# A change to a kernel

A Trainium2 kernel in raw Bass. Each change is traced through the code before it is run; then its result is given, and at the end why.

## The inputs

From the reference program:

~~~python
D_MODEL = 1024
BATCH = 1
SEQ = 128
DEPTH = 2
DEC_BATCH = 1
DEC_SEQ = 128
PAST_LEN = 128
GRID_W = 64
N_EVEN = (DEPTH + 1) // 2
N_ODD = DEPTH // 2
N_DIR = 2
HY_W = D_MODEL // 2
HY_ORDER = 2
HY_BANDS = 16
HY_EMB = 1 + 2 * HY_BANDS
HY_FF = 64
ML_W = D_MODEL // 2
ML_HEADS = 4
ML_HD = ML_W // ML_HEADS
ML_CHUNK = 64
EVEN_IN = 3 * HY_W + 4 * ML_W + N_DIR * 2 * ML_HEADS
ATT_HEADS = 16
ATT_HD = D_MODEL // ATT_HEADS
ATT_KV = 4
ATT_G = ATT_HEADS // ATT_KV
WINDOW = 128
QBLOCK = 128
ROPE_BASE = 10000.0
ODD_IN = (ATT_HEADS + 2 * ATT_KV) * ATT_HD
D_FF = 2816
N_EXPERTS = 8
TOP_K = 2
EPS = 1e-6
NEG = -1e30
kernel_name = "hyena_mlstm_swa_moe_diffusion_step"
~~~

The reference program's inputs, by name, type and shape:

~~~text
x_prompt: float32 [1, 128, 1024]
x_sample: float32 [1, 128, 1024]
state_C: float32 [1, 1, 2, 4, 128, 128]
state_n: float32 [1, 1, 2, 4, 128]
state_m: float32 [1, 1, 2, 4]
cache_k: float32 [1, 1, 4, 128, 64]
cache_v: float32 [1, 1, 4, 128, 64]
c: float32 [1, 1024]
c_ctx: float32 [1024]
norm1_g: float32 [2, 1024]
norm2_g: float32 [2, 1024]
w_ada: float32 [2, 1024, 6144]
b_ada: float32 [2, 6144]
ev_w_in: float32 [1, 1024, 3600]
ev_conv: float32 [1, 3, 1536]
hy_w1: float32 [1, 33, 64]
hy_b1: float32 [1, 64]
hy_w2: float32 [1, 64, 64]
hy_b2: float32 [1, 64]
hy_w3: float32 [1, 64, 2048]
hy_freq: float32 [1, 2, 64]
hy_d: float32 [1, 2, 512]
ml_b_gate: float32 [1, 2, 2, 4]
ml_norm_g: float32 [1, 4, 128]
ev_w_out: float32 [1, 1024, 1024]
ff_w1: float32 [1, 1024, 2816]
ff_w3: float32 [1, 1024, 2816]
ff_w2: float32 [1, 2816, 1024]
at_w_qkv: float32 [1, 1024, 1536]
at_q_g: float32 [1, 64]
at_k_g: float32 [1, 64]
at_sink: float32 [1, 16]
at_w_out: float32 [1, 1024, 1024]
moe_w_router: float32 [1, 1024, 8]
moe_b_router: float32 [1, 8]
moe_w1: float32 [1, 8, 1024, 2816]
moe_w3: float32 [1, 8, 1024, 2816]
moe_w2: float32 [1, 8, 2816, 1024]
~~~

## The kernel

This version passes the check below. Parts that the changes do not touch are left out, as marked.

~~~python
from contextlib import ExitStack
import concourse.bass as bass
import numpy as np
from concourse import mybir
ALU = mybir.AluOpType
ACT = mybir.ActivationFunctionType
F32 = mybir.dt.float32
F32R = mybir.dt.float32r
I32 = mybir.dt.int32
AX = mybir.AxisListType.X
P = 128
D = 1024
KD = D // P
G = 2
T = 128
HW = 512
# ... lines 17 to 20 left out
NE = 8
QH, KV, AHD = 16, 4, 64
ROWS = 40
TW = 256
# ... lines 25 to 27 left out
NCH = FF // TW
NFW = 3 * NCH
HALFK = KD // 2
PAIRS = NE // 2
# ... lines 32 to 36 left out
def _columns():
    at = 0
    for name, n in (("ident", P), ("eps", 1), ("one", 1), ("pair", 32), ("keep", 2), ("quad", 4), ("head", 4), ("spread", 2 * G * ROWS),
# ... lines 40 to 48 left out
def constants():
# ... lines 50 to 54 left out
    put("ident", np.eye(P))
# ... lines 56 to 91 left out
    j = np.arange(NE)
    put("tri", np.broadcast_to((j[None, :] < j[:, None]).astype(float)[None], (P, NE, NE)).copy())
# ... lines 94 to 107 left out
def trunk(nc, a, o):
    with ExitStack() as ctx:
        ctx.enter_context(nc.allow_non_contiguous_dma(reason="vectors of at most 4 KB into columns"))
        def sb(name, shape, dt=F32):
            return ctx.enter_context(nc.sbuf_tensor(name, shape, dt))
        def sem(name):
            return ctx.enter_context(nc.semaphore(name))
# ... lines 115 to 118 left out
        x_hi = sb("x_hi", [P, KD, G * T], F32R)
        x_lo = sb("x_lo", [P, KD, G * T], F32R)
# ... lines 121 to 127 left out
        condz = sb("condz", [P, KD, 62])
        mask_r = sb("mask_r", [P, 2, P], F32R)
        ident_r = sb("ident_r", [P, P], F32R)
        warmed = sb("warmed", [P, 8])
        adac = sb("adac", [P, P])
        modc = sb("modc", [P, 2, 6, KD, G])
        sca = sb("sca", [P, 4, KD, G])
# ... lines 135 to 144 left out
        nst = sb("nst", [P, 16])
        msm = sb("msm", [P, 96])
        mlx = sb("mlx", [ROWS, 2])
        flag = sb("flag", [1, 1], I32)
        with nc.sbuf_tensor("arena", [P, 16896], F32) as arena:
# ... lines 150 to 158 left out
        x_lo2 = sb("x_lo2", [P, KD, T], F32R)
        sb("arena_3", [P, 12800 - 11264 - D])
        g_hi = sb("g_hi", [P, 2, TW], F32R)
        g_lo = sb("g_lo", [P, 2, TW], F32R)
        xr_lo = sb("xr_lo", [P, G, D], F32R)
        x_hi2 = sb("x_hi2", [P, KD, T], F32R)
        hF = Gb[:, :, :].rearrange("p g n -> p (g n)").rearrange("p (k n) -> p k n", k=KD)
# ... lines 166 to 168 left out
        ident = C("ident")
        crow = arena[0:G * KD, 2048:2048 + P]
# ... lines 171 to 189 left out
        hyhw3 = arena[0:64, 14848:16896]
# ... lines 191 to 226 left out
        ld_k = sem("ld_first_constants")
# ... lines 228 to 235 left out
        ld_h = sem("ld_hyena")
# ... lines 237 to 239 left out
        ld_n = sem("ld_states")
# ... lines 241 to 243 left out
        ld_r = sem("ld_router")
# ... lines 245 to 339 left out
        st_t = sem("selector_turned_taken")
        x_h = sem("input_high_parts")
        x_l = sem("input_low_parts")
        cb = sem("combine_ready")
        cb_t = sem("combine_taken")
        hi_ok = sem("weight_high_parts")
        lo_ok = sem("weight_low_parts")
        used = sem("tile_used")
        ada_used = sem("ada_tile_used")
        h_sa = sem("hidden_silu")
        h_g = sem("hidden_gated")
        h_t = sem("hidden_turned")
        gh_ok = sem("hidden_high_parts")
        gl_ok = sem("hidden_low_parts")
        y_a = sem("ffn_taken_by_act")
        y_d = sem("ffn_taken_by_dve")
# ... lines 356 to 361 stand in the diff
            return [w[:, c0:c0 + n].rearrange("(k p) n -> p k n", p=P)]
        def halves(w, c0, n=512):
            t = columns(w, c0, n)[0]
            return [t[:, 0:HALFK, :], t[:, HALFK:KD, :]]
        base_q, base_v, base_o, base_g = 3 * HW, 3 * HW + 2 * HW, 3 * HW + 3 * HW, 3 * HW + 4 * HW
        NB = 6 * D // 512
        stream, is_ada, IN, AD = [], [], [], []
        def put_ada(m):
            for t in halves(a["w_ada"][m // NB], 512 * (m % NB)):
                AD.append(len(stream))
                stream.append(t)
                is_ada.append(True)
        def put_in(t):
            IN.append(len(stream))
            stream.append(t)
            is_ada.append(False)
# ... lines 378 to 385 stand in the diff
        for i, c0 in enumerate(PAIR_COLUMNS):
            for h, t in enumerate(halves(w_in, c0)):
                put_in(t)
                put_ada(9 + 2 * i + h)
        for m in range(19, 24):
            put_ada(m)
        OUT = []
        for t in halves(a["ev_w_out"][0], 0) + halves(a["ev_w_out"][0], 512):
            OUT.append(len(stream))
            stream.append(t)
            is_ada.append(False)
        FF0 = len(stream)
        late = []
        QKV_BLOCKS = (2, 0, 1)
        for w in QKV_BLOCKS:
            late += halves(a["at_w_qkv"][0], 512 * w)
# ... lines 402 to 405 left out
        NCHE, NFE = NE * NCH, NE * NFW
# ... lines 407 to 429 left out
        def tile_columns(n):
            return 16 * KD if n == IN[0] else 2048
# ... lines 432 to 501 left out
        def _(sp):
# ... lines 503 to 510 left out
            def load(n, kind, c, w1, w3, w2):
                place, filled, _ = raw_slot(n)
                cols_, rows_ = slice(TW * c, TW * c + TW), slice(HALFK * (kind == "B"), HALFK * (kind == "B") + HALFK)
# ... lines 514 to 516 left out
                else:
                    t = place.rearrange("p (k n) -> p k n", k=HALFK)
                    sp.dma_start(t[:, :, 0:TW], w1(rows_, cols_)).then_inc(filled, 16)
                    sp.dma_start(t[:, :, TW:2 * TW], w3(rows_, cols_)).then_inc(filled, 16)
# ... lines 521 to 551 left out
                sp.wait_ge(stored, 16 * 8)
            sp.wait_ge(stored_st, STATE_STORES)
            sp.wait_ge(stored_kv, 32)
            sp.wait_ge(stored, 16 * 4)
        @block.gpsimd
        def _(pool):
            gp = nc.gpsimd
            gp.memset(condz[:], 0.0).then_inc(cond_s, 1)
            gp.dma_start(ada_rows[0:96, :], a["b_ada"].rearrange("l (j p) -> (l j) p", p=P)).then_inc(ld_a, 16)
            gp.dma_start(ada_rows[96:112, :], a["norm1_g"].rearrange("l (k p) -> (l k) p", p=P)).then_inc(ld_a, 16)
            gp.dma_start(ada_rows[112:128, :], a["norm2_g"].rearrange("l (k p) -> (l k) p", p=P)).then_inc(ld_a, 16)
            gp.memset(ones[:], 1.0).then_inc(pz, 1)
            gp.memset(gb[:], 0.0).then_inc(pz, 1)
            gp.memset(m0[:], 0.0).then_inc(pz, 1)
            pool.wait_ge(ada_used, 3)
            gp.dma_start(hyw1[:], a["hy_w1"][0]).then_inc(ld_h, 16)
            gp.dma_start(hyp[:, 0:64], a["hy_w2"][0]).then_inc(ld_h, 16)
# ... lines 569 to 574 stand in the diff
                for g in range(G):
                    r = 32 * d + 4 * g
# ... lines 577 to 588 stand in the diff
                    pool.wait_ge(cv_ok, 2 * w)
                gp.dma_start(convw, a["ev_conv"][0][:, HW * w:HW * w + HW].rearrange("(a w) n -> a w n", a=1)
                             .to_broadcast([P, 3, HW])).then_inc(ld_cw, 16)
                if w == 0:
# ... lines 593 to 598 stand in the diff
            def spread_gates(s):
                for g in range(G):
                    gp.dma_start(Gb[:, g, :], gate_rows[s, g:g + 1, :].to_broadcast([P, D])).then_inc(gb_l, 16)
            pool.wait_ge(gt_w, 16)
            spread_gates(0)
            pool.wait_ge(x_l, inputs_split(2))
            spread_gates(1)
            pool.wait_ge(resid, 2)
            for odd in range(2):
                other = slice(0, 64) if odd else slice(64, 128)
                gp.memset(akT[odd][other], 0.0).then_inc(az, 1)
                gp.memset(ckT[odd][other], 0.0).then_inc(az, 1)
            for d in range(2):
                gp.dma_start(ckd[:, :, d, :], a["cache_k"][0, 0].rearrange("v s n -> s v n")).then_inc(ld_at, 16)
            gp.dma_start(cv.rearrange("p (v n) -> p v n", v=KV), a["cache_v"][0, 0].rearrange("v s n -> s v n")
                         ).then_inc(ld_at, 16)
            gp.dma_start(qkg[:, 0:64], a["at_q_g"].to_broadcast([P, AHD])).then_inc(ld_at, 16)
            gp.dma_start(qkg[:, 64:128], a["at_k_g"].to_broadcast([P, AHD])).then_inc(ld_at, 16)
            gp.dma_start(sinkb, a["at_sink"].to_broadcast([P, QH])).then_inc(ld_at, 16)
            pool.wait_ge(x_l, inputs_split(3))
# ... lines 619 to 628 left out
            pool.wait_ge(cb_t, 4 * (NE - 1))
            last_gate = rw[:, 68:88].rearrange("p (g e) -> p g e", g=G)[:, :, NE:NE + 1]
            for q in range(4):
                g, c = q // 2, slice(512 * (q % 2), 512 * (q % 2) + 512)
                chained(gp.tensor_tensor(stage[:], acc[:, g, c], Gb[:, g, c], ALU.mult))
                chained(gp.tensor_tensor(x[:, g, c], x[:, g, c], stage[:], ALU.add))
                chained(gp.tensor_scalar(acc[:, g, c], Gb[:, g, c], last_gate[:, g, :], None, ALU.mult))
                pool.sem_inc(x_sum, 1)
        @block.scalar
        def _(eng):
# ... lines 639 to 644 left out
            eng.dma_start(crow[0:KD, :], a["c_ctx"].rearrange("(k p) -> k p", p=P)).then_inc(ld_c, 16)
            eng.dma_start(crow[KD:2 * KD, :], a["c"].rearrange("a (k p) -> (a k) p", p=P)).then_inc(ld_c, 16)
            eng.dma_start(cst[:, 0:NFIRST], a["constants"][:, 0:NFIRST]).then_inc(ld_k, 16)
# ... lines 648 to 653 left out
            turned_c = bank[3][:, 0:G * KD].rearrange("p (g k) -> p k g", g=G)
            eng.wait_ge(cond_s, 1)
            sc.copy(condz[:, :, 30:32], turned_c).then_inc(cond_s, 1)
            def high(n):
                high_of(eng, n)
# ... lines 659 to 667 left out
            def norm_root(i):
                if i:
                    warm(ACT.Sqrt)
                if i == 0:
                    eng.wait_ge(ld_x, 32)
                    eng.wait_ge(ld_k, 16)
# ... lines 674 to 681 left out
            def take_turned(s, norm):
                if norm is None:
                    for q in range(4):
                        g, h = q // 2, q % 2
                        eng.wait_ge(turned, 4 * s + q + 1)
                        sc.copy(x_hi[:, 4 * h:4 * h + 4, T * g:T * g + T],
                                bank[4 + q][:, :].rearrange("p (j n) -> p j n", j=4)).then_inc(x_h, 1)
                    return
                l, part = norm % 2, 3 * (norm // 2)
                eng.wait_ge(modc_ok, 1 if norm == 0 else 2)
                n = 2 * MODULATED.index(s)
                for h in range(2):
                    eng.wait_ge(turned, 4 * s + h + 1)
                    for j in range(4):
                        k = 4 * h + j
                        ins = sc.activation(hF[:, k, 0:T], bank[4 + h][:, P * j:P * j + P], ACT.Identity,
                                            bias=modc[:, l, part, k, 0:1], scale=sca[:, norm, k, 0:1])
                    ins.then_inc(hT_a, 1)
                    if s < 5:
                        k4 = slice(4 * h, 4 * h + 4)
                        eng.wait_ge(hT_a, n + h + 1)
                        sc.copy(x_hi[:, k4, 0:T], hF[:, k4, 0:T]).then_inc(x_h, 1)
                        eng.wait_ge(hT_d, n + h + 1)
                        sc.copy(x_hi[:, k4, T:2 * T], hF[:, k4, T:2 * T]).then_inc(x_h, 1)
# ... lines 706 to 712 left out
            def silu(f, c):
                eng.wait_ge(used, n_split(f, at_b(c)))
                for g in range(f[0]):
# ... lines 716 to 718 left out
                    sc.activation(sa[b], up[:, 0:TW], ACT.Silu).then_inc(h_sa, 1)
            def hidden_high(f, c):
                for g in range(f[0]):
                    b, _, turn = unit_at(f, c, g)
                    eng.wait_ge(h_t, n_unit(f, c, g))
                    sc.copy(g_hi[:, b, :], turn[:, 0:TW]).then_inc(gh_ok, 1)
# ... lines 725 to 751 left out
            def pair(t, n, fn):
                high(n + SPL)
                take_pair(t, fn)
                high(n + SPL + 1)
            def block_of(dst, c0):
                return lambda g, b: sc.copy(dst[:, g, c0:c0 + 512], b[:, :])
            def filter_sines(n):
                eng.wait_ge(f_arg, n + 1)
                sc.activation(sinb[0:64, 4 + n, :], sinb[0:64, 3, :], ACT.Sin).then_inc(f_sin, 1)
            def take_spectra(q):
                eng.wait_ge(f_spec, q + 1)
                sc.copy(spec[:, q // 3, q % 3, :], bank[4 + q % 2][:, :]).then_inc(f_spt, 1)
            def weights(q):
                eng.wait_ge(g_colt, 1)
                eng.wait_ge(wt_mm, q + 1)
                d, g = q // 2, q % 2
                for h in range(NH):
                    r = 32 * d + 4 * g + h
                    ins = sc.activation(ST[:, 4 * q + h, :], bank[4 + q % 2][:, P * h:P * h + P], ACT.Exp,
                                        bias=cols[:, 0, r:r + 1])
                ins.then_inc(wt_ok, 1)
# ... lines 773 to 781 stand in the diff
            high(IN[2])
            take_proj(1, two_heads(qT, 0))
            high(IN[3])
            take_proj(2, two_heads(qT, 1))
            eng.wait_ge(f_tap, 1)
            for r in range(2):
                sc.activation(mags[:, r, :], taps[:, 2 * r, :], ACT.Abs)
                sc.activation(magb[:, r, :], taps[:, 2 * r + 1, :], ACT.Abs).then_inc(f_abs, 1)
            eng.wait_ge(g_in, 1)
            link(sc.activation(rowq[:, 2, :], rowq[:, 1, :], ACT.Abs))
            link(sc.activation(rowq[:, 3, :], rowq[:, 2, :], ACT.Exp, scale=-1.0))
            sc.activation(rowq[:, 8, :], rowq[:, 3, :], ACT.Ln, bias=C("one", ROWS)).then_inc(g_f, 1)
            high(IN[4])
            take_proj(3, two_heads(kT, 0))
            high(IN[5])
            take_proj(4, two_heads(kT, 1))
            high(IN[6])
            eng.wait_ge(g_mu, 1)
            sc.activation(rowq[:, 9, :], rowq[:, 6, :], ACT.Exp, bias=m0[:, 0:1], scale=-1.0)
            sc.activation(rowq[:, 10, :], rowq[:, 7, :], ACT.Exp, scale=-1.0)
            sc.activation(rowq[:, 11, :], rowq[:, 5, :], ACT.Exp, bias=mlx[:, 1:2]).then_inc(g_ex, 1)
# ... lines 803 to 830 stand in the diff
                eng.wait_ge(cs_ok, d + 1)
                sc.copy(cout[:, d, :], bank[4 + d][:, :]).then_inc(cs_t, 1)
            sc.copy(sml[:, 240:248], bank[3][:, 288:296]).then_inc(cs_t, 1)
            eng.wait_ge(hs_q, 1)
            sc.activation(sml[:, 40:48], sml[:, 32:40], ACT.Sqrt, bias=C("eps"), scale=1.0 / HD).then_inc(hs_r, 1)
            stage_rows(2)
            high(OUT[0])
            high(OUT[1])
            take_turned(1, None)
            gate_rows_out()
            high(OUT[2])
            high(OUT[3])
            high(FF0)
            high(FF0 + 1)
            eng.wait_ge(cs_t, 3)
            eng.dma_start(o["C"][0, 0].rearrange("d h i j -> i (d h) j"),
# ... lines 847 to 849 left out
            take_turned(2, 2)
            high(FF0 + 2)
            for c in range(NCH):
                chunk(FFN0, c)
            high(QKV0)
            hidden_high(FFN0, NCH - 1)
            high(QKV0 + 1)
            eng.wait_ge(stored_st, STATE_STORES)
            norm_root(2)
            take_turned(3, 1)
            high(QKV0 + 2)
# ... lines 861 to 908 left out
            take_turned(4, None)
            for n in range(AOUT + 3, AOUT + 6):
                high(n)
            eng.wait_ge(stored_kv, 32)
            norm_root(3)
            take_turned(5, 3)
            high(MOE0 + 2)
# ... lines 916 to 930 left out
            def experts(r):
# ... lines 932 to 937 left out
                for t in range(NCHE):
                    e, c = t // NCH, t % NCH
                    chunk(f, t)
                    if c == 3:
                        eng.wait_ge(st_mm, NE * r + e + 1)
                        sc.copy(PselT[e % 2][:], bank[2][:, 0:G * T]).then_inc(st_t, 1)
                    if e % 2 and e < NE - 1 and 6 <= c < 10:
# ... lines 945 to 961 left out
        def _(eng):
# ... lines 963 to 968 left out
            def bc(ap, n):
                return ap.unsqueeze(len(ap.shape)).to_broadcast([*ap.shape, n])
            link(v_.memset(mlx[:], 0.0))
            def low(n0, n1=None):
                for n in range(n0, n0 + 1 if n1 is None else n1):
                    low_of(eng, n)
# ... lines 975 to 1019 left out
            def take_turned(s, norm):
                if norm is None:
                    for q in range(4):
                        g, h = q // 2, q % 2
                        part = slice(4 * h, 4 * h + 4), slice(T * g, T * g + T)
                        eng.wait_ge(x_h, inputs_split(s) - 3 + q)
                        v_.tensor_tensor(x_lo[:, part[0], part[1]], bank[4 + q][:, :].rearrange("p (j n) -> p j n", j=4),
                                         x_hi[:, part[0], part[1]].bitcast(F32), ALU.subtract).then_inc(x_l, 1)
                    return
                l, part = norm % 2, 3 * (norm // 2)
                for h in range(2):
                    eng.wait_ge(turned, 4 * s + 2 + h + 1)
                    if h == 0:
                        eng.wait_ge(modc_ok, 1 if norm == 0 else 2)
                    for j in range(4):
                        k = 4 * h + j
                        ins = v_.tensor_scalar(hF[:, k, T:2 * T], bank[6 + h][:, P * j:P * j + P],
                                               sca[:, norm, k, 1:2], modc[:, l, part, k, 1:2], ALU.mult, ALU.add)
                    ins.then_inc(hT_d, 1)
                    if s < 5:
                        k4 = slice(4 * h, 4 * h + 4)
                        for g in range(G):
                            c = slice(T * g, T * g + T)
                            eng.wait_ge(x_h, inputs_split(s) - 3 + 2 * h + g)
                            v_.tensor_tensor(x_lo[:, k4, c], hF[:, k4, c], x_hi[:, k4, c].bitcast(F32), ALU.subtract
                                             ).then_inc(x_l, 1)
                if s < 5:
                    eng.wait_ge(x_l, inputs_split(s))
            def add_projection(n0, s):
                out = OUT if s == 0 else list(range(AOUT, AOUT + 4))
                ahead = (FF0, FF0 + 1) if s == 0 else (AOUT + 4, AOUT + 5)
                low(out[3])
                if s:
                    low(ahead[0])
                eng.wait_ge(gb_l, 32 * (s + 1))
                for i in range(4):
                    n, g, c = n0 + i, i % 2, slice(512 * (i // 2), 512 * (i // 2) + 512)
                    eng.wait_ge(used, sp_of(out[2 * (i // 2)]) + 2)
                    link(v_.tensor_tensor(tmpr[:, g, :], out_bank(n)[:, :], Gb[:, g, c], ALU.mult))
                    v_.tensor_tensor(x[:, g, c], x[:, g, c], tmpr[:, g, :], ALU.add).then_inc(ro_t, 1)
                    if i == 1:
# ... lines 1061 to 1066 stand in the diff
            eng.wait_ge(ada_col, 1)
            link(mod_columns(0, 0, 4))
# ... lines 1069 to 1077 stand in the diff
            low(IN[2])
            eng.wait_ge(f_mm, 3)
            eng.wait_ge(ld_f, 16)
            for q in range(4):
                ins = v_.tensor_tensor(taps[:, q, :], bank[4 + q][:, :], decay, ALU.mult)
            ins.then_inc(f_tap, 1)
            link(v_.memset(rowq[:, 4:8, :], 0.0))
            magnitudes(0)
            magnitudes(1)
            low(IN[3])
            eng.wait_ge(ld_g, 16 * 6)
            eng.wait_ge(g_rows, 1)
            v_.tensor_scalar(rowq[:, 0, :], bank[3][0:ROWS, 256:256 + P], gb[:, 0:1], None, ALU.add)
            v_.tensor_scalar(rowq[:, 1, :], bank[3][0:ROWS, 256 + P:256 + 2 * P], gb[:, 1:2], None, ALU.add).then_inc(g_in, 1)
            low(IN[4])
            low(IN[5])
            eng.wait_ge(g_f, 1)
            link(v_.scalar_tensor_tensor(rowq[:, 2, :], rowq[:, 1, :], 0.0, rowq[:, 8, :], ALU.min, ALU.subtract))
            fwd, bwd = slice(0, 8), slice(32, 40)
            v_.tensor_tensor_scan(rowq[fwd, 4, :], ones[fwd, :], rowq[fwd, 2, :], 0.0, ALU.mult, ALU.add)
            link(v_.tensor_tensor_scan(rowq[bwd, 4, ::-1], ones[bwd, :], rowq[bwd, 2, ::-1], 0.0, ALU.mult, ALU.add))
            link(v_.tensor_tensor(rowq[:, 5, :], rowq[:, 0, :], rowq[:, 4, :], ALU.subtract))
            v_.tensor_tensor_scan(rowq[fwd, 6, :], ones[fwd, :], rowq[fwd, 5, :], m0[fwd, 0:1], ALU.mult, ALU.max)
            link(v_.tensor_tensor_scan(rowq[bwd, 6, ::-1], ones[bwd, :], rowq[bwd, 5, ::-1], m0[bwd, 0:1],
                                       ALU.mult, ALU.max))
            link(v_.tensor_tensor(rowq[:, 7, :], rowq[:, 4, :], rowq[:, 6, :], ALU.add))
            v_.tensor_copy(mlx[fwd, 0:1], rowq[fwd, 7, P - 1:P])
            v_.tensor_copy(mlx[bwd, 0:1], rowq[bwd, 7, 0:1])
            v_.tensor_scalar(mlx[fwd, 1:2], rowq[fwd, 6, P - 1:P], -1.0, None, ALU.mult)
            v_.tensor_scalar(mlx[bwd, 1:2], rowq[bwd, 6, 0:1], -1.0, None, ALU.mult)
            v_.scalar_tensor_tensor(rowh.rearrange("p (h n) -> p h n", h=NH),
                                    rowq[:, 6, :].unsqueeze(1).to_broadcast([ROWS, NH, P]), -1.0,
                                    bc(C("head", ROWS), P), ALU.mult, ALU.mult).then_inc(g_mu, 1)
# ... lines 1111 to 1123 stand in the diff
                w, g = c // 2, c % 2
                uc = u[:, g, HW * w:HW * w + HW]
                eng.wait_ge(ld_cw, 16 * (w + 1))
                eng.wait_ge(tj_t, 7 + c + 1)
                if c >= 2:
                    eng.wait_ge(cv_mm, c - 1)
                for i in range(2):
                    ins = v_.tensor_tensor(hyT0[:, 2 * (c % 2) + i, :], uc, convw[:, 2 * i, :], ALU.mult)
                ins.then_inc(cw_ok, 1)
                eng.wait_ge(cw_ok, c + 1)
                link(v_.tensor_tensor(uc, uc, convw[:, 1, :], ALU.mult))
            def conv_sum(c):
                w, g = c // 2, c % 2
                uc = u[:, g, HW * w:HW * w + HW]
                eng.wait_ge(cv_mm, c + 1)
                v_.tensor_tensor(uc, uc, bank[4 + c % 2][:, :], ALU.add).then_inc(cv_ok, 1)
            def weighted(q):
                g = q % 2
                eng.wait_ge(wt_ok, q + 1)
                eng.wait_ge(qk_ok, 2)
# ... lines 1144 to 1171 stand in the diff
                re, im = zre[n % 2], zim[n % 2]
                eng.wait_ge(fz_mm, n + 1)
                if n >= 2:
                    eng.wait_ge(iz_mm, n - 1)
                v_.tensor_tensor(re, bank[6][:, :], A, ALU.mult)
                link(v_.tensor_tensor(ztmp, bank[7][:, :], B, ALU.mult))
                link(v_.tensor_tensor(re, re, ztmp, ALU.subtract))
                v_.tensor_tensor(im, bank[6][:, :], B, ALU.mult)
                link(v_.tensor_tensor(ztmp, bank[7][:, :], Dd, ALU.mult))
                link(v_.tensor_tensor(im, im, ztmp, ALU.add))
                eng.sem_inc(fz_ok, 1)
            def hyena_gate(n):
                r, g = n // 2, n % 2
                eng.wait_ge(iz_mm, n + 1)
                dst = xn[:, g, 0:HW] if r else u[:, g, 0:HW]
                v_.tensor_tensor(dst, u[:, g, HW * (1 + r):HW * (2 + r)], bank[6][:, :], ALU.mult).then_inc(iz_ok, 1)
            def by_direction(j):
# ... lines 1189 to 1245 left out
            link(v_.tensor_tensor(sigo, sigo, mgain.unsqueeze(1).to_broadcast([P, G, HW]), ALU.mult))
# ... lines 1247 to 1256 left out
            low(OUT[0])
            take_turned(1, None)
            low(OUT[1])
# ... lines 1260 to 1271 left out
            low(OUT[2])
# ... lines 1273 to 1275 left out
            def gated(f, c):
                for g in range(f[0]):
                    b, up, _ = unit_at(f, c, g)
                    eng.wait_ge(h_sa, n_unit(f, c, g))
                    v_.tensor_tensor(grow[b], sa[b], up[:, TW:2 * TW], ALU.mult).then_inc(h_g, 1)
            def hidden_low(f, c):
                for g in range(f[0]):
                    b, _, turn = unit_at(f, c, g)
                    eng.wait_ge(gh_ok, n_unit(f, c, g))
                    v_.tensor_tensor(g_lo[:, b, :], turn[:, 0:TW], g_hi[:, b, :].bitcast(F32), ALU.subtract
# ... lines 1286 to 1307 left out
            take_turned(2, 2)
            low(FF0 + 2)
            for c in range(NCH):
                chunk(FFN0, c)
            low(QKV0)
# ... lines 1313 to 1325 left out
            take_turned(3, 1)
            low(QKV0 + 1)
            low(QKV0 + 2)
            stats = sml[:, 0:48].rearrange("p (g n) -> p g n", g=G)
            for b, w in enumerate(QKV_BLOCKS):
                nh = 8 if w < 2 else KV
                c = slice(8 * w, 8 * w + nh)
                if b < 2:
                    low(QKV0 + 3 + 2 * b)
                if b == 0:
                    low(QKV0 + 4)
# ... lines 1337 to 1346 left out
                for g in range(G):
# ... lines 1348 to 1350 left out
                    link(v_.tensor_tensor(qk, qk, gain.unsqueeze(1).to_broadcast([P, nh, AHD]), ALU.mult))
                half = qkv[:, 1, 512 * w:512 * w + AHD * nh].rearrange("p (h a b n) -> p h a b n", a=2, b=2, n=16)
                a1, a2 = half[:, :, :, 0, :], half[:, :, :, 1, :]
                cos, sin = (C(n).rearrange("p (a n) -> p a n", a=2).unsqueeze(1).to_broadcast([P, nh, 2, 16])
# ... lines 1355 to 1377 left out
            def maxima(v):
# ... lines 1379 to 1386 left out
                s4 = sinkb[:, 4 * v:4 * v + 4].unsqueeze(1).to_broadcast([P, 2, 4])
# ... lines 1388 to 1394 left out
            def values(v):
# ... lines 1396 to 1402 left out
                for g in range(G):
                    ins = v_.tensor_tensor(xn[:, g, TW * v:TW * v + TW].rearrange("p (h n) -> p h n", h=4),
                                           bank[b][:, TW * g:TW * g + TW].rearrange("p (h n) -> p h n", h=4),
# ... lines 1406 to 1408 left out
            for v in range(KV):
# ... lines 1410 to 1412 left out
                if v < 3:
                    low(AOUT + v)
# ... lines 1415 to 1417 left out
            take_turned(4, None)
            add_projection(4, 2)
            norm_rows(3)
            take_turned(5, 3)
            low(MOE0 + 2)
# ... lines 1423 to 1429 left out
            cmp1 = rw[:, 128:256].rearrange("p (g i j) -> p g i j", g=G, i=NE)
            cmp2 = rw[:, 256:384].rearrange("p (g i j) -> p g i j", g=G, i=NE)
            eng.wait_ge(ld_r, 32)
            eng.wait_ge(r_mm, 1)
            for g in range(G):
                ins = v_.tensor_tensor(L[:, g, :], bank[3 * g][:, 0:NE], msm[:, 64:72], ALU.add)
            link(ins)
            link(v_.tensor_reduce(top, L, AX, ALU.max))
            v_.tensor_tensor(E, L, bc(top, NE), ALU.subtract).then_inc(r_l, 1)
            Li = L.unsqueeze(3).to_broadcast([P, G, NE, NE])
            Lj = L.unsqueeze(2).to_broadcast([P, G, NE, NE])
            lower = C("tri").rearrange("p (i j) -> p i j", i=NE).unsqueeze(1).to_broadcast([P, G, NE, NE])
# ... lines 1442 to 1456 left out
            def router_gates():
# ... lines 1458 to 1461 left out
                link(v_.tensor_tensor(gates[:, :, 1:9], E, bc(dsum, NE), ALU.mult))
# ... lines 1463 to 1493 left out
            def experts(r):
                f = experts_of(r)
                if r:
                    eng.wait_ge(st_mm, NE * r)
# ... lines 1498 to 1507 left out
                for t in range(NCHE):
                    e, c = t // NCH, t % NCH
                    chunk(f, t)
                    if e and c in (1, 2):
                        combined(NE * r + e - 1, r, e - 1, c - 1)
                    if e % 2 and e < NE - 1:
                        if c == 4:
                            eng.wait_ge(st_mm, NE * r + e + 1)
# ... lines 1516 to 1524 left out
                for i in range(2):
                    c = slice(512 * i, 512 * i + 512)
                    for g in range(G):
                        eng.wait_ge(cb, 4 * (NE * r + NE - 1) + 2 * i + g + 1)
# ... lines 1529 to 1531 left out
                        else:
                            link(v_.scalar_tensor_tensor(acc[:, g, c], out, gates[:, g, NE:NE + 1], acc[:, g, c],
# ... lines 1534 to 1542 left out
        def _(eng):
# ... lines 1544 to 1554 left out
            def ada_half(i):
                n, m = AD[i], i // 2
                p = phase_of(m)
                first, last = (i == 2 * PHASES[p][0]), (i == 2 * PHASES[p][1] - 1)
                row = 2 * (m - PHASES[p][0])
                place, filled, count = raw_slot(n)
                eng.wait_ge(filled, count)
                if first and p:
                    eng.wait_ge(ada_stg, p)
                w = place.rearrange("p (k n) -> p k n", k=HALFK)
                for kk in range(HALFK):
                    k = HALFK * (i % 2) + kk
                    ins = mm(bank[2][32 * kk:32 * kk + 32, :], condz[:, k, 30 - row:62 - row], w[:, kk, :], first, last)
                ins.then_inc(ada_used, 1)
            def ada(m):
                ada_half(2 * m)
                ada_half(2 * m + 1)
# ... lines 1572 to 1578 left out
            def idle_products(b, n):
                for _i in range(n):
                    mm(bank[b][:, :], ident_r[:], ident_r[:].unsqueeze(1).to_broadcast([P, 4, P]), True, True)
            def turn_rows(s):
                for q in range(4):
# ... lines 1584 to 1586 left out
                    for j in range(4):
                        c = 512 * half + P * j
                        ins = pe.transpose(bank[4 + q][:, P * j:P * j + P], xn[:, g, c:c + P], ident)
                    ins.then_inc(turned, 1)
            def wait_inputs(s, i):
                first = 2 if s in MODULATED else 3
                eng.wait_ge(x_l, inputs_split(s) - (0 if i else 4 - first))
            def proj(t, n, width):
                eng.wait_ge(lo_ok, sp_of(n) + 1)
                if t >= 2:
                    eng.wait_ge(tj_t, t - 1)
                b = in_bank(t)
                if width is None:
                    w_h, w_l = split_tile(n, KD)
                    for h in range(2):
                        c = slice(P * h, P * h + P)
                        for k in range(KD):
                            ins = split3(b[:, TW * h:TW * h + TW], x_hi[:, k, :], x_lo[:, k, :], w_h[:, k, c],
                                         w_l[:, k, c], False, k == 0, k == KD - 1)
                else:
                    w_h, w_l = (t_[:, sp_of(n) % SPL, 0:KD * width].rearrange("p (k n) -> p k n", k=KD) for t_ in (w_hi, w_lo))
                    for k in range(KD):
                        if k == HALFK:
                            wait_inputs(0, 1)
                        ins = split3(b[0:width, 0:G * T], x_hi[:, k, :], x_lo[:, k, :], w_h[:, k, :], w_l[:, k, :],
                                     False, k == 0, k == KD - 1)
                ins.then_inc(used, 1)
            def pair_half(s, n, i, banks, ready):
# ... lines 1615 to 1617 left out
                for g in range(G):
                    if i == 0:
                        ready(g)
                    for kk in range(HALFK):
                        k, c = HALFK * i + kk, slice(T * g, T * g + T)
                        ins = split3(banks[g][:, :], x_hi[:, k, c], x_lo[:, k, c], w_h[:, kk, :], w_l[:, kk, :],
                                     True, k == 0, k == KD - 1)
# ... lines 1625 to 1640 left out
                eng.wait_ge(cw_ok, c + 1)
                for i in range(2):
                    ins = mm(bank[4 + c % 2][:, :], C("shift")[:, P * i:P * i + P], hyT0[:, 2 * (c % 2) + i, :],
                             i == 0, i == 1)
                ins.then_inc(cv_mm, 1)
            def weight_logs(q):
                out = bank[4 + q % 2][:, :]
                mm(out, selq[:, q, :], rowh, True, False)
                masked = mask_r[:, q // 2, :].unsqueeze(1).to_broadcast([P, NH, P])
                mm(out, ident_r[:], masked, False, True).then_inc(wt_mm, 1)
            eng.wait_ge(ld_k, 16)
            eng.wait_ge(cond_r, 1)
            pe.transpose(bank[3][:, 0:G * KD], crow, ident[0:G * KD, 0:G * KD]).then_inc(cond_m, 1)
            eng.wait_ge(cond_s, 2)
            ada(0)
            ada(1)
            eng.wait_ge(ld_a, 48)
# ... lines 1658 to 1679 stand in the diff
            ins.then_inc(f_mm, 1)
            eng.wait_ge(tj_t, 1)
            for f in range(2):
                for g in range(G):
                    c = ROWS * (G * f + g)
                    ins = mm(bank[3][0:ROWS, 256 + P * f:256 + P * f + P], C("spread", 16)[:, c:c + ROWS],
                             gcol[:, T * g:T * g + T], g == 0, g == 1)
            ins.then_inc(g_rows, 1)
            ada(6)
            proj(2, IN[2], None)
            ada(7)
            eng.wait_ge(pz, 3)
            for r in range(2):
                eng.wait_ge(f_sum, r + 1)
                mm(bank[6 + r][:, :], ones[:, :], mags[:, r, :], True, True).then_inc(f_mm, 1)
            proj(3, IN[3], None)
            ada(8)
            proj(4, IN[4], None)
            ada(9)
            mixer_half(5, 0)
            ada(10)
            eng.wait_ge(ld_d, 16)
            mixer_half(5, 1)
            ada(11)
# ... lines 1704 to 1706 left out
            for i, r in enumerate((5, 9, 10, 11)):
                ins = mm(bank[3][:, 256 + 64 * i:256 + 64 * i + ROWS], rowq[:, r, :], ident[0:ROWS, 0:ROWS], True, True)
            ins.then_inc(g_col, 1)
            mixer_half(7, 0)
            ada(12)
# ... lines 1712 to 1714 left out
            ada(13)
# ... lines 1716 to 1728 left out
            ada(14)
# ... lines 1730 to 1737 left out
            ada(15)
# ... lines 1739 to 1743 left out
            ada(16)
# ... lines 1745 to 1749 left out
            ada(17)
# ... lines 1751 to 1765 left out
            ada(18)
            eng.wait_ge(st_ok, 4)
            fft(0)
            eng.wait_ge(ld_n, 32)
# ... lines 1770 to 1773 left out
            for d in range(NDIR):
                for h in range(NH):
                    ins = mm(bank[3][:, 272 + 4 * d + h:273 + 4 * d + h], qT[:, h, T:2 * T], nst[:, 4 * d + h:4 * d + h + 1],
# ... lines 1777 to 1790 left out
            ada(19)
# ... lines 1792 to 1797 left out
            for h in range(NH):
                ins = pe.transpose(bank[0][:, P * h:P * h + P], kT[:, h, 0:T], ident)
            ins.then_inc(kr_ok, 1)
            ada(20)
# ... lines 1802 to 1809 left out
            ada(21)
# ... lines 1811 to 1820 left out
            ada(22)
            fft(3)
            ada(23)
# ... lines 1824 to 1827 left out
            def out_proj(n0, w0):
                for i in range(2):
# ... lines 1830 to 1837 left out
                    for h in range(2):
                        pair_half(1 if n0 == 0 else 4, w0[2 * i + h], h, [out_bank(n + g) for g in range(G)], ready)
                        if n == 0 and h == 0:
                            eng.wait_ge(gt_c, 1)
                            pe.transpose(bank[3][0:64, 256:256 + P], stage[:, 0:64], ident).then_inc(gt_m, 1)
            out_proj(0, OUT)
            def wide(f, c, i):
# ... lines 1845 to 1850 left out
                for g in range(f[0]):
# ... lines 1852 to 1855 left out
                    for kk in range(HALFK):
# ... lines 1857 to 1860 left out
                        ins = mm(up[:, :], xl, hi[:, kk, :], False, k == KD - 1)
                ins.then_inc(used, 1)
            def turn_hidden(f, c):
                for g in range(f[0]):
                    b, _, turn = unit_at(f, c, g)
                    eng.wait_ge(h_g, n_unit(f, c, g))
                    for j in range(2):
                        ins = pe.transpose(turn[:, P * j:P * j + P], grow[b][:, P * j:P * j + P], ident)
# ... lines 1869 to 1900 left out
            idle_products(7, 14)
            turn_rows(2)
            eng.wait_ge(ro_t, 4)
            idle_products(0, 8)
# ... lines 1905 to 1913 left out
            idle_products(3, 17)
            turn_rows(3)
            idle_products(3, 6)
            for b in range(3):
                in_pair(15 + 2 * b, QKV0 + 2 * b)
                if b == 1:
                    eng.wait_ge(k_dup, 1)
                    eng.wait_ge(ld_at, 16 * 6)
                    for q in range(3):
                        for v in range(KV):
                            src = (kd[:, q, v] if q < 2 else ckd[:, v]).rearrange("p d n -> p (d n)")
                            ins = pe.transpose(bank[3 + 2 * q][:, P * v:P * v + P], src, ident)
                        ins.then_inc(at_t, 1)
            def turn_queries(w):
                eng.wait_ge(q_ok, w + 2)
                for g in range(G):
                    for j in range(4):
                        c = 512 * w + P * j
                        ins = pe.transpose(bank[4 + 2 * g + w][:, P * j:P * j + P], qkv[:, g, c:c + P], ident)
# ... lines 1933 to 1944 left out
            idle_products(6, 15)
# ... lines 1946 to 1953 left out
            for v in range(KV):
# ... lines 1955 to 1957 left out
                if v in (0, 3):
                    idle_products(7, 10 if v == 0 else 6)
                eng.wait_ge(sc_e, v + 1)
                for q in range(3):
# ... lines 1962 to 1964 left out
                    for j in range(4):
                        i = 4 * q + j
                        ins = pe.transpose(bank[6 + n % 2][:, P * j:P * j + P], Pb[v % 2][:, P * i:P * i + P], ident)
                    ins.then_inc(pt_mm, 1)
                idle_products(b + 1, 3)
                eng.wait_ge(pt_t, 3 * v + 3)
                for h in range(4):
# ... lines 1972 to 1974 left out
                    out = bank[b][:, TW + AHD * h:TW + AHD * h + AHD]
# ... lines 1976 to 1981 left out
            idle_products(7, 14)
            turn_rows(5)
            eng.wait_ge(ro_t, 8)
            eng.wait_ge(ld_r, 32)
            idle_products(2, 4)
            for h in range(2):
                eng.wait_ge(hT_a, 7 + h)
                eng.wait_ge(hT_d, 7 + h)
                for g in range(G):
                    for k in range(4 * h, 4 * h + 4):
                        ins = mm(bank[3 * g][:, 0:NE], hF[:, k, T * g:T * g + T], msm[:, NE * k:NE * k + NE],
                                 k == 0, k == KD - 1)
            ins.then_inc(r_mm, 1)
            for q in range(4):
                h, g = q // 2, q % 2
                for j in range(4):
                    k = 4 * h + j
                    ins = pe.transpose(bank[6 - 2 * h + g][:, P * j:P * j + P], hF[:, k, T * g:T * g + T], ident)
# ... lines 2000 to 2007 left out
            idle_products(0, 3)
# ... lines 2009 to 2028 left out
            def combine_last(n):
                eng.wait_ge(st_t, n + 1)
                for i in range(2):
# ... lines 2032 to 2034 left out
                    for g in range(G):
                        sel_ = PselT[(NE - 1) % 2][:, T * g:T * g + T]
                        mm(last_bank(i, g)[:, :], sel_, y_hi[:, c], True, False)
                        mm(last_bank(i, g)[:, :], sel_, y_lo[:, c], False, True).then_inc(cb, 1)
            def experts(r):
# ... lines 2040 to 2048 left out
                for t in range(NCHE):
                    e, c = t // NCH, t % NCH
                    n = NE * r + e
# ... lines 2052 to 2066 left out
                    if c == 3:
# ... lines 2068 to 2070 left out
                        for g in range(G):
                            ins = pe.transpose(bank[2][:, T * g:T * g + T],
                                               Psel[:, g, T * (e % 2):T * (e % 2) + T].bitcast(F32), ident)
                        ins.then_inc(st_mm, 1)
                    if e % 2 and e < NE - 1 and 6 <= c < 10:
# ... lines 2076 to 2083 left out
                combine_last(NE * r + NE - 1)
# ... lines 2085 to 2089 left out
_INS = ["x_prompt", "x_sample", "state_C", "state_n", "state_m", "cache_k", "cache_v", "c", "c_ctx",
        "norm1_g", "norm2_g", "w_ada", "b_ada", "ev_w_in", "ev_conv", "hy_w1", "hy_b1", "hy_w2", "hy_b2", "hy_w3",
        "hy_freq", "hy_d", "ml_b_gate", "ml_norm_g", "ev_w_out", "ff_w1", "ff_w3", "ff_w2", "at_w_qkv", "at_q_g",
        "at_k_g", "at_sink", "at_w_out", "moe_w_router", "moe_b_router", "moe_w1", "moe_w3", "moe_w2"]
# ... lines 2094 to 2109 left out
~~~

## The check

Each version is built for the chip and then run in the instruction-level simulator with its race detector on. The run must end, and the outputs must be finite and agree with the reference within bounds. A version can fail by a data race, a semaphore race, a deadlock, NaN or inf, wrong values, a read of memory that it has not written, or a refusal by the build. The simulator fills memory that was never written with NaN and refuses most reads of bytes that still belong to an earlier tile.

## Change 1, to the kernel above

~~~diff
--- before.py
+++ after.py
@@ -356,6 +356,7 @@
         y_half = sem("expert_rows_half_summed")
         x_sum = sem("experts_but_last_added")
         pool_c = sem("pool_chain")
+        idr_ok = sem("fp32r_identity_ready")
         fin = sem("output_rows")
         w_in = a["ev_w_in"][0]
         def columns(w, c0, n):
@@ -378,8 +379,10 @@
         for m in range(4):
             put_ada(m)
         put_in(columns(w_in, base_g, 16)[0])
+        put_in(columns(w_in, base_q, TW)[0])
         put_ada(4)
-        for i in range(4):
+        put_ada(5)
+        for i in range(1, 4):
             put_in(columns(w_in, base_q + TW * i, TW)[0])
             put_ada(5 + i)
         PAIR_COLUMNS = (base_v, 0, HW, 2 * HW, base_o)
@@ -569,6 +572,7 @@
             gp.dma_start(hyp[:, 64:65], a["hy_b1"].rearrange("a n -> n a")).then_inc(ld_h, 16)
             gp.dma_start(hyp[:, 65:66], a["hy_b2"].rearrange("a n -> n a")).then_inc(ld_h, 16)
             gp.dma_start(hyp[:, 66:68], a["hy_freq"][0].rearrange("a n -> n a")).then_inc(ld_h, 16)
+            pool.wait_ge(x_l, 4)
             gp.dma_start(hyhw3, a["hy_w3"][0]).then_inc(ld_h, 16)
             pool.wait_ge(pz, 3)
             for d in range(NDIR):
@@ -577,12 +581,6 @@
                     gp.dma_start(gb[r:r + 4, :], a["ml_b_gate"][0, d].rearrange("f h -> h f")).then_inc(ld_g, 16)
                 gp.dma_start(m0[32 * d + 4:32 * d + 8, :],
                              a["state_m"][0, 0, d].rearrange("(h a) -> h a", a=1)).then_inc(ld_g, 16)
-                gp.dma_start(nst[:, 4 * d:4 * d + 4], a["state_n"][0, 0, d].rearrange("h n -> n h")
-                             ).then_inc(ld_n, 16)
-            gp.dma_start(msm[:, 0:64].rearrange("p (k n) -> p k n", k=KD),
-                         a["moe_w_router"][0].rearrange("(k p) n -> p k n", p=P)).then_inc(ld_r, 16)
-            gp.dma_start(msm[:, 64:72], a["moe_b_router"].to_broadcast([P, NE])).then_inc(ld_r, 16)
-            pool.wait_ge(x_l, 4)
             gp.dma_start(skip, a["hy_d"].rearrange("a o n -> a (o n)")).then_inc(ld_h2, 16)
             for w in range(3):
                 if w:
@@ -593,6 +591,11 @@
                     pool.wait_ge(f_spt, 6)
                     for d in range(NDIR):
                         gp.dma_start(stateC[d], a["state_C"][0, 0, d].rearrange("h i j -> i h j")).then_inc(ld_C[d], 16)
+                        gp.dma_start(nst[:, 4 * d:4 * d + 4], a["state_n"][0, 0, d].rearrange("h n -> n h")
+                                     ).then_inc(ld_n, 16)
+                    gp.dma_start(msm[:, 0:64].rearrange("p (k n) -> p k n", k=KD),
+                                 a["moe_w_router"][0].rearrange("(k p) n -> p k n", p=P)).then_inc(ld_r, 16)
+                    gp.dma_start(msm[:, 64:72], a["moe_b_router"].to_broadcast([P, NE])).then_inc(ld_r, 16)
             pool.wait_ge(cv_ok, 6)
             gp.dma_start(mgain, a["ml_norm_g"].rearrange("a h n -> a (h n)").to_broadcast([P, HW])
                          ).then_inc(ld_mg, 16)
@@ -773,9 +776,9 @@
             norm_root(0)
             stage_rows(0)
             high(IN[0])
+            high(IN[1])
+            take_turned(0, 0)
             eng.dma_start(cst[:, NFIRST:NHELD], a["constants"][:, NFIRST:NHELD]).then_inc(ld_d, 16)
-            take_turned(0, 0)
-            high(IN[1])
             take_proj(0, lambda b: sc.copy(gcol, b[0:16, 0:G * T]))
             filter_sines(0)
             filter_sines(1)
@@ -803,28 +806,28 @@
             for d in range(NDIR):
                 eng.dma_start(o["m"][0, 0, d].rearrange("(h a) -> h a", a=1), mlx[32 * d:32 * d + 4, 0:1]
                               ).then_inc(stored_st, 16)
+            high(IN[7])
             take_pair(5, block_of(vrow, 0))
-            high(IN[7])
+            high(IN[8])
             take_spectra(0)
             take_spectra(1)
-            high(IN[8])
             take_spectra(2)
             take_spectra(3)
+            high(IN[9])
             take_pair(7, block_of(u, 0))
-            high(IN[9])
+            high(IN[10])
             take_spectra(4)
             take_spectra(5)
-            high(IN[10])
+            high(IN[11])
             take_pair(9, block_of(u, HW))
-            high(IN[11])
+            high(IN[12])
             weights(0)
             weights(1)
-            high(IN[12])
+            high(IN[13])
             take_pair(11, block_of(u, 2 * HW))
-            high(IN[13])
+            high(IN[14])
             weights(2)
             weights(3)
-            high(IN[14])
             take_pair(13, lambda g, b: sc.activation(sigo[:, g, :], b[:, :], ACT.Sigmoid))
             stage_rows(1)
             for d in range(NDIR):
@@ -1061,6 +1064,8 @@
                         if s == 0:
                             low(ahead[0])
                         low(ahead[1])
+            eng.wait_ge(ld_k, 16)
+            v_.tensor_copy(ident_r[:], ident).then_inc(idr_ok, 1)
             eng.wait_ge(ac_mm, 1)
             v_.tensor_copy(adac[:], bank[0][:, 3 * P:4 * P]).then_inc(ac_t, 1)
             norm_rows(0)
@@ -1069,9 +1074,9 @@
             mod_scales(0, 0).then_inc(modc_ok, 1)
             take_turned(0, 0)
             low(IN[0])
-            eng.wait_ge(ld_h, 16 * 6)
+            low(IN[1])
+            eng.wait_ge(ld_h, 16 * 5)
             filter_args(0)
-            low(IN[1])
             eng.wait_ge(turned, 4)
             v_.tensor_copy(selq, bc(C("quad", ROWS), P)).then_inc(sel_ok, 1)
             filter_args(1)
@@ -1111,13 +1116,12 @@
             low(IN[6])
             eng.wait_ge(ld_h2, 16)
             normalised(0)
+            low(IN[7])
             normalised(1)
-            low(IN[7])
             eng.wait_ge(g_col, 1)
             v_.tensor_copy(cols[:, :, 0:ROWS], bank[3][:, 256:512].rearrange("p (i n) -> p i n", i=4)[:, :, 0:ROWS]
                            ).then_inc(g_colt, 1)
             eng.wait_ge(ld_d, 16)
-            v_.tensor_copy(ident_r[:], ident)
             v_.tensor_copy(mask_r[:].rearrange("p d n -> p (d n)"), C("mask")).then_inc(mk_ok, 1)
             low(IN[8])
             def conv_taps(c):
@@ -1144,28 +1148,28 @@
                 v_.scalar_tensor_tensor(ST[:, 4 * q:4 * q + 4, :],
                                         bank[6 + g][:, :].rearrange("p (h n) -> p h n", h=NH), HD ** -0.5,
                                         ST[:, 4 * q:4 * q + 4, :], ALU.mult, ALU.mult).then_inc(st_ok, 1)
+            low(IN[9])
             conv_taps(0)
             conv_taps(1)
-            low(IN[9])
+            low(IN[10])
             conv_sum(0)
             conv_sum(1)
-            low(IN[10])
+            low(IN[11])
             conv_taps(2)
             conv_taps(3)
-            low(IN[11])
+            low(IN[12])
             weighted(0)
             weighted(1)
             conv_sum(2)
             conv_sum(3)
-            low(IN[12])
+            low(IN[13])
             conv_taps(4)
             conv_taps(5)
-            low(IN[13])
+            low(IN[14])
             weighted(2)
             weighted(3)
             conv_sum(4)
             conv_sum(5)
-            low(IN[14])
             def fft_product(n):
                 r = n // 2
                 A, B, Dd = spec[:, r, 0, :], spec[:, r, 1, :], spec[:, r, 2, :]
@@ -1658,22 +1662,26 @@
             pe.transpose(bank[0][:, 3 * P:4 * P], ada_rows, ident).then_inc(ac_mm, 1)
             ada(2)
             turn_rows(0)
-            ada(3)
+            eng.wait_ge(idr_ok, 1)
+            ada_half(6)
+            idle_products(1, 5)
+            ada_half(7)
+            idle_products(1, 3)
             ada_cols(0)
-            ada_half(8)
-            ada_half(9)
+            ada(4)
             eng.wait_ge(modc_ok, 1)
-            eng.wait_ge(ld_h, 16 * 6)
+            eng.wait_ge(ld_h, 16 * 5)
             eng.wait_ge(ld_f, 16)
             mm(bank[3][0:64, 256:256 + P], hyw1[:], zt, True, True).then_inc(f_mm, 1)
+            idle_products(1, 10)
             wait_inputs(0, 0)
             eng.wait_ge(ac_t, 1)
             proj(0, IN[0], 16)
+            proj(1, IN[1], None)
             eng.wait_ge(f_sin, 1)
             mm(bank[3][0:64, 256 + P:256 + 2 * P], hyp[:, 0:64], sinb[0:64, 4, :], True, True).then_inc(f_mm, 1)
-            proj(1, IN[1], None)
-            ada_half(10)
-            ada_half(11)
+            ada(5)
+            eng.wait_ge(ld_h, 16 * 6)
             eng.wait_ge(f_sin, 2)
             for q in range(4):
                 ins = mm(bank[4 + q][:, :], sinb[0:64, 5, :], hyhw3[:, HW * q:HW * q + HW], True, True)
~~~

### Trace

1. Hunks, in order.
- New semaphore `idr_ok`.
- Stream: IN[1] is queued right behind IN[0], then ada 4 and 5. The later order is IN[2], ada 6, IN[3], ada 7, IN[4], ada 8.
- Pool: `pool.wait_ge(x_l, 4)` moves up to stand before the `hyhw3` load, which is the sixth increment of `ld_h`.
- Pool: the `nst` and `msm` loads (`ld_n`, `ld_r`) move behind `f_spt` 6.
- ACT start: `high(IN[1])` and `take_turned(0, 0)` now come before the `ld_d` DMA.
- ACT and DVE middle: `high`/`low` of IN[7] to IN[14] move earlier.
- DVE: `ident_r` is copied early behind `ld_k`, with `idr_ok`; the later copy is removed. The `ld_h` wait drops from 96 to 80.
- PE: idle products into bank 1, ada 4 as a whole, proj(1) before the second filter product, `ld_h` 80 first and 96 later.

2. Stream order against PE order. The queue holds m = 0 to 3, IN[0], IN[1], 4, 5, IN[2], 6 and so on. PE takes ada(3), ada(4), proj(0), proj(1), ada(5), ada(6), proj(2), ada(7). The AD indices stay in order of m. Could ada(4) wait on a raw slot that PE itself must free? IN[0] and IN[1] are freed by `high` and `low`. DVE's `low(IN[0])`, `low(IN[1])` need `take_turned(0, 0)`, which depends on `turn_rows(0)` and `ada_cols(0)`, both before ada(4). No cycle shows in the printed lines; the slot arithmetic is left out.

3. `idr_ok`. DVE waits `ld_k` 16, a semaphore with one DMA, then copies `ident` into `ident_r` and increments. PE waits `idr_ok` 1 before its first `idle_products(1, 5)`. Input F32 and output F32R in SBUF suit a VectorE copy. PE's later reader, `weight_logs`, runs behind the same PE wait. The write precedes every printed read.

4. Bank 1. The idle products use groups of 5, 3 and 10, all before proj(0), each with `True, True`. Can a reader of bank 1 be active then? The rows are turned into banks 4 to 7, the condition into bank 3, ada into bank 2, and `adac` is read from bank 0. The first projection products are issued later by the same engine, whose PSUM writes the Trainium skill says land in issue order. No collision appears.

5. `nst` and `msm`. Their waits, `ld_n` 32 and `ld_r` 32, are full totals: two loads each. The new place is in the `w == 0` branch, after `f_spt` 6. PE needs `ld_n` only after fft(0); ACT reaches `take_spectra(5)` without them. Closed by `eng.wait_ge(ld_n, 32)` and the two `ld_r` waits.

6. `high`/`low` shifts. With a ring of two split tiles, IN[9] would need IN[7] used, which is `mixer_half(7, 0)`. ACT asks for it after `take_pair(5, ...)` and the spectra 0 to 3. At the end, IN[14] would on that guess need IN[12] used, that is the second half of pair 11, before `weights(2)`. Whether PE puts `weight_logs(2)` ahead of that half lies in lines left out. The printed lines show no cycle.

7. `ld_h`. Pool issues, behind `pool.wait_ge(ada_used, 3)`, five loads: `hyw1`, `hyp[:, 0:64]`, `hyp[:, 64:65]`, `hyp[:, 65:66]` and `hyp[:, 66:68]`. They sum to 80. Then comes `pool.wait_ge(x_l, 4)` and the sixth, `hyhw3`, to 96. Before the change both waiters asked for 96, the total, so only all six could meet them. Now PE and DVE ask for 80 while 96 is reachable.

8. Can the sixth load's increments arrive before those waits are met by the first five? That would be closed if `x_l` 4 followed the completion of the five loads, or followed the waits at 80. `x_l` reaches 4 through DVE's `take_turned(0, 0)`: two halves times two groups. Its inputs are `turned`, `modc_ok`, `x_h` and `hT_d`/`hT_a`. ACT's side waits for `modc_ok`, `turned` and `hT_d`. None of these lines waits on `ld_h`.

9. The waiters themselves: DVE runs `take_turned(0, 0)`, `low(IN[0])`, `low(IN[1])` and only then `eng.wait_ge(ld_h, 16 * 5)`. So the increments that release `hyhw3` stand before DVE's wait in its own program. On PE the wait at 80 comes after `modc_ok` 1 and is not upstream of `x_l` either. `hyhw3` may thus be in flight at both waits.

10. Is the shared queue a rescue? The Trainium skill says that DMAs of one issuer do not complete in order, and that two in flight on one semaphore let the later one's engine completions fill the count; each engine posts its own +1. For instance 72 from the first five plus 8 from `hyhw3` makes 80 while a column of `hyp` is still missing. A Pool wait on `ld_h` 80 between the fifth and sixth loads would have to exist; the diff shows the context lines there, and only the `x_l` wait is present.

11. Consequence of that wait: PE reads `hyw1` and DVE's `filter_args(0)` follows it, presumably on `hyp`. In ordinary timing the five small loads finish long before `x_l` 4, so values would likely be right; but the order is unproved. PE's later `eng.wait_ge(ld_h, 16 * 6)` correctly covers the `hyhw3` reads.

12. Other partial waits for comparison: `ld_cw` asks 16 * (w + 1), but load w follows `cv_ok` 2 * w, which DVE gives only after its previous `ld_cw` wait. `gb_l` 32 is likewise followed by a dependency before `spread_gates(1)`. Those chains order the increments; `ld_h` now has none.

13. Weighing. No certain deadlock or wrong operand was found. The fault is that `ld_h` >= 80 can be met by a mix of increments from six loads. It holds in the ordering graph whatever the usual timing, and a detector that tracks semaphore order should name it at the first wait at 80. The unguarded read of `hyw1` or `hyp` is its second face. The forecast is a semaphore race; the leading alternative is a pass, if the detector takes one queue's increments as ordered.

Verdict before the run: it fails with a semaphore race (chance of passing: 24 in 100).

### Result

The version failed with a semaphore race.

~~~text
SemaphoreRace: Pool (I-1998) increments semaphore 116:ld_hyena from 80 to 96 and is not ordered after PE (I-8570)'s wait for it >= 80, which can be met by Pool (I-1992) (incremented it to 16), Pool (I-1993) (incremented it to 32), Pool (I-1994) (incremented it to 48), Pool (I-1995) (incremented it to 64), Pool (I-1996) (incremented it to 80) and also by Pool (I-1993) (incremented it to 32), Pool (I-1994) (incremented it to 48), Pool (I-1995) (incremented it to 64), Pool (I-1996) (incremented it to 80) and this update: on hardware the wait may pass after either.
~~~

## Trying a fix

Steps 7 to 10 found this. I-1992 to I-1996 are the five loads before `hyhw3`, I-1998 is that sixth load taking `ld_hyena` from 80 to 96, and PE's I-8570 is the new `16 * 5` wait. Pool must wait for 80 before issuing `hyhw3`.

~~~diff
--- before.py
+++ after.py
@@ -574,4 +574,5 @@
             gp.dma_start(hyp[:, 66:68], a["hy_freq"][0].rearrange("a n -> n a")).then_inc(ld_h, 16)
             pool.wait_ge(x_l, 4)
+            pool.wait_ge(ld_h, 16 * 5)
             gp.dma_start(hyhw3, a["hy_w3"][0]).then_inc(ld_h, 16)
             pool.wait_ge(pz, 3)
~~~

Pool's wait for 80 precedes the sixth load in program order, so only the first five can meet it. Their completion then orders the last 16 increments behind everything that the PE and DVE waits count. The five loads need nothing after `ada_used` 3, so no cycle arises. The remaining risk is a fault hidden so far, chiefly the slot order of `high(IN[14])` and `low(IN[14])` against left-out PE lines. Chance of passing: 82 in 100.

The patched version passed the check.

The pass confirms that the `ld_h` race is gone, in the simulator, not on a chip. The patch cures it. "Pool must wait for 80" is too strong: a semaphore of its own for `hyhw3`, with PE's `16 * 6` wait changed to a wait on it, would also do. The patch gives up overlap between the five small loads and `hyhw3`, and holds Pool's later instructions behind it. The feared deadlock over `high(IN[14])` rested on left-out lines and did not occur.

## Why change 1 failed

An increment that a `>=` wait does not count is safe when ordered after the wait or after the increments that it counts; the sixth load's was neither. Before the change both `ld_h` waits asked for `16 * 6`, the full total. The Trainium skill's DMA page states that two DMAs in flight on one semaphore can fill each other's count, so a chip could read `hyw1` stale; not run.

The trace in hindsight. The forecast was right, and by the real cause: steps 7 to 10 hold. Step 10's "would have to exist" is too narrow, since a separate semaphore would also do.

Step 1 overstates one detail: DVE's `low(IN[8])` stands unmoved in the diff. Step 6 rested on a guess, "a ring of two split tiles", since the value of `SPL` is not printed, and step 11's "presumably on `hyp`" rested on the left-out `filter_args`. The result settles step 13's doubt: the detector does not take one queue's increments as ordered. The patched version keeps the stream order, the idle products and the moved loads, so the deadlock and bank doubts are settled for the simulator.

To carry over. When a DMA wait is lowered to less than its semaphore's full total, check that the later load on that semaphore is issued only after that wait or after the loads it counts have completed; otherwise add such a wait before the later load or give it its own semaphore.
